# A change to a kernel

A Trainium2 kernel in raw Bass. Each change is traced through the code before it is run; then its result is given, and at the end why.

## The inputs

From the reference program:

~~~python
D_MODEL = 1024
BATCH = 1
SEQ = 1024
DEPTH = 2
DEC_BATCH = 1
DEC_SEQ = 512
PAST_LEN = 128
GRID_W = 64
NA_HEADS = 8
NA_HEAD_DIM = 64
NA_WIN_ROWS = 8
NA_WIN_COLS = 16
NA_W = NA_HEADS * NA_HEAD_DIM
CONV_CH = 512
CONV_WIDTH = 31
MLA_HEADS = 8
MLA_NOPE = 64
MLA_ROPE = 32
MLA_V = 64
Q_LORA = 256
KV_LORA = 128
ROPE_THETA = 10000.0
ATTN_BLOCK = 128
MLA_W = MLA_HEADS * MLA_V
FNET_GROUPS = 4
FNET_GROUP_DIM = 128
FNET_W = FNET_GROUPS * FNET_GROUP_DIM
PLE_DIM = 256
EPS = 1e-6
N_EVEN = (DEPTH + 1) // 2
N_ODD = DEPTH // 2
EVEN_SPLITS = (NA_W, NA_W, NA_W, NA_W, CONV_CH, CONV_CH, CONV_CH)
ODD_SPLITS = (Q_LORA, KV_LORA, MLA_ROPE, MLA_W, FNET_W, FNET_W)
EVEN_IN = sum(EVEN_SPLITS)
ODD_IN = sum(ODD_SPLITS)
kernel_name = "hybrid_natten_conformer_mla_fnet_encoder"
_drawn_inputs = setup_inputs
def setup_inputs(seed: int = 0) -> dict:
    key = jax.random.key(seed)
    ks = jax.random.split(key, 24)
    f32 = jnp.float32
    def nrm(k, shape, fan_in):
        return jax.random.normal(k, shape, f32) * (fan_in ** -0.5)
    def gain(k, shape):
        return 1.0 + 0.02 * jax.random.normal(k, shape, f32)
    return {
        "x_prompt": jax.random.normal(ks[0], (BATCH, SEQ, D_MODEL), f32),
        "x_sample": jax.random.normal(ks[1], (DEC_BATCH, DEC_SEQ, D_MODEL), f32),
        "p_prompt": jax.random.normal(ks[2], (DEPTH, BATCH, SEQ, PLE_DIM), f32),
        "p_sample": jax.random.normal(ks[3], (DEPTH, DEC_BATCH, DEC_SEQ, PLE_DIM), f32),
        "g_pre": gain(ks[4], (DEPTH, D_MODEL)),
        "g_post": gain(ks[5], (DEPTH, D_MODEL)),
        "w_ple": nrm(ks[6], (DEPTH, PLE_DIM, D_MODEL), PLE_DIM),
        "w_ple_gate": nrm(ks[7], (DEPTH, D_MODEL, D_MODEL), D_MODEL),
        "w_in_e": nrm(ks[8], (N_EVEN, D_MODEL, EVEN_IN), D_MODEL),
        "rpb": 0.1 * jax.random.normal(ks[9], (N_EVEN, NA_HEADS, 2 * NA_WIN_ROWS - 1, 2 * NA_WIN_COLS - 1), f32),
        "dw_w": nrm(ks[10], (N_EVEN, CONV_WIDTH, CONV_CH), CONV_WIDTH),
        "dw_b": 0.02 * jax.random.normal(ks[11], (N_EVEN, CONV_CH), f32),
        "cln_g": gain(ks[12], (N_EVEN, CONV_CH)),
        "cln_b": 0.02 * jax.random.normal(ks[13], (N_EVEN, CONV_CH), f32),
        "w_out_e": nrm(ks[14], (N_EVEN, NA_W + CONV_CH, D_MODEL), NA_W + CONV_CH),
        "w_in_o": nrm(ks[15], (N_ODD, D_MODEL, ODD_IN), D_MODEL),
        "q_norm_g": gain(ks[16], (N_ODD, Q_LORA)),
        "kv_norm_g": gain(ks[17], (N_ODD, KV_LORA)),
        "w_uq": nrm(ks[18], (N_ODD, Q_LORA, MLA_HEADS * (MLA_NOPE + MLA_ROPE)), Q_LORA),
        "w_ukv": nrm(ks[19], (N_ODD, KV_LORA, MLA_HEADS * (MLA_NOPE + MLA_V)), KV_LORA),
        "w_out_o": nrm(ks[20], (N_ODD, MLA_W + FNET_W, D_MODEL), MLA_W + FNET_W),
    }
def setup_inputs(seed=0):
    import zlib
    import numpy as np
    out = dict(_drawn_inputs(seed))
    spreads = {}
    factors = {'g_post': 2.951,
     'rpb': 3.265,
     'cln_g': 3.467,
     'cln_b': 3.714,
     'q_norm_g': 8.0,
     'kv_norm_g': 8.0}
    for name, (base, spread) in spreads.items():
        noise = np.random.default_rng([zlib.crc32(name.encode()), seed]).standard_normal(out[name].shape)
        drawn = base * np.exp(spread * noise) if base else spread * noise
        out[name] = __import__('jax').numpy.asarray(drawn.astype(out[name].dtype))
    for name, factor in factors.items():
        out[name] = (out[name] * factor).astype(out[name].dtype)
    return out
~~~

## The kernel

This version passes the check below. Parts that the changes do not touch are left out, as marked.

~~~python
import math
from contextlib import ExitStack
import concourse.bass as bass
from concourse import mybir
import numpy as np
F32 = mybir.dt.float32
F32R = mybir.dt.float32r
ALU = mybir.AluOpType
ACT = mybir.ActivationFunctionType
AX = mybir.AxisListType
P = 128
D = 1024
SEQS = (1024, 512)
TOK = sum(SEQS)
# ... lines 15 to 17 left out
HALF = 512
HEADS = 8
DH = 64
ROPE = 32
PLE = 256
GRID = 64
# ... lines 24 to 38 left out
class Ctx:
# ... lines 40 to 54 left out
    def sem(self, name):
        s = self.nc.alloc_semaphore(name=name)
        self.sems.append(s)
        return s
    def dram(self):
# ... lines 60 to 62 left out
        self.v = d("v_by_window", GRID, 4, TOK // (4 * GRID), HALF)
# ... lines 64 to 83 left out
    def sb(self, name, shape, dt=F32):
        return self.stack.enter_context(self.nc.sbuf_tensor(name, shape, dt))
# ... lines 86 to 93 left out
    def sb(self, name, shape, dt=F32):
        off = -(-self.at // 32) * 32
        self.at = off + 4 * math.prod(shape[1:])
        return self.nc.alloc_sbuf_tensor_at(name, list(shape), dt, offset=off)
# ... lines 98 to 146 left out
def project(g, pe, name, fm, order, psum, unit0, free, done, banks=8, width=HALF, step=None):
    for j in range(12):
# ... lines 149 to 151 left out
        for k in range(KC):
# ... lines 153 to 155 left out
            for a, m in THREE:
                if fm:
                    c, b = order[j]
                    mm = pe.matmul(psum[:, u % banks], w_at(g, name, a, k * HALF + c * P, P),
                                   g.XT[m][:, k, b * 512:(b + 1) * 512], start=i == 0, stop=i == 3 * KC - 1)
                else:
                    mm = pe.matmul(psum[:, u % banks, 0:width], g.XT[a][:, k, j * P:(j + 1) * P],
# ... lines 163 to 168 left out
def in_even(g, na, os):
    nc = g.nc
    names = ["u0", "u1", "q", "v", "k", "ga", "gb"]
    sb = g.region(g.after_rows).sb
# ... lines 173 to 198 left out
    st = ExitStack()
    banks = st.enter_context(nc.psum_tensor("ie_ps", [P, 8, HALF], F32))
    ps, ps_n = banks[:, 0:6], banks[:, 6:8]
    ps_c = [banks[:, 5:7].rearrange("p a c -> p (a c)"), banks[:, 7]]
# ... lines 203 to 205 left out
    ev_act, ev_dve, tanhed = g.sem("ie_ev_act"), g.sem("ie_ev_dve"), g.sem("ie_tanhed")
# ... lines 207 to 217 left out
    U = len(kinds)
    GB, Y0, UB = U - 12, U - 14, 5
    by_act = [0]
    by_dve = [0]
    slot = []
    hi_slot = []
    for kd in kinds:
        by_act.append(by_act[-1] + (kd in ("tanh_u", "copy", "v")))
        by_dve.append(by_dve[-1] + (kd not in ("tanh_u", "v")))
        slot.append(sum(x in ("copy", "gate") for x in kinds[:len(slot)]) if kd in ("copy", "gate") else None)
        hi_slot.append(sum(x in ("copy", "v") for x in kinds[:len(hi_slot)]) if kd in ("copy", "v") else None)
    n_tanh = [sum(x in ("tanh_u", "gate") for x in kinds[:i]) for i in range(U + 1)]
    tanh_used = [by_dve[u + 1 + (kd == "tanh_u")] for u, kd in enumerate(kinds) if kd in ("tanh_u", "gate")]
# ... lines 231 to 247 left out
    g.in_even_evicted = lambda u: (ev_dve, by_dve[u])
    g.in_even_normed = (yrow, 3 * NT)
    g.in_even_stored = [(stored[i], lo_out(i, U)) for i in range(4)]
    SCALE = {"q": DH ** -0.5, "v": 0.5, "k": 1.0}
    def free(pe, u):
        if u >= UB:
            if kinds[u - UB] in ("tanh_u", "v"):
                pe.wait_ge(ev_act, by_act[u - UB + 1])
            else:
                pe.wait_ge(ev_dve, by_dve[u - UB + 1])
# ... lines 258 to 276 left out
    def _(sp):
# ... lines 278 to 288 left out
        for t in range(4):
            load_x(t)
            if t == 1:
                sp.dma_start(g.ident[:], g.c_ident).then_inc(ident_in, 16)
# ... lines 293 to 298 left out
        for u, kd in enumerate(kinds):
# ... lines 300 to 312 left out
            if kd in ("copy", "gate"):
                if u >= GB:
                    sp.wait_ge(mixed, j + 1)
                else:
                    sp.wait_ge(ev_dve, by_dve[u + 1])
# ... lines 318 to 320 left out
            if kd == "v":
                sp.wait_ge(ev_act, by_act[u + 1])
                for i in range(2):
                    sp.dma_start(g.v[:, 2 * j % 4 + i, j // 2, :],
                                 stage_hi[i * GRID:(i + 1) * GRID, hi_slot[u] % 4].bitcast(F32)).then_inc(hi_stored[hi_slot[u] % 4], 16)
            if u - CONV_LAG in conv_end:
                store_conv(conv_end.index(u - CONV_LAG))
            if u == Y0 - 4:
                sp.wait_ge(conv_stored, 16 * 8)
                for i in range(4):
                    sp.wait_ge(hi_stored[i], hi_out(i, U))
# ... lines 332 to 336 left out
                na.load_first_rows(sp)
            if u == GB + 1:
                na.load_first_heads(sp, mm_done, 12 * PIDX["gb"])
    first = lambda part, n: w_at(g, names[0], part, n * QCOLS, QCOLS)
    @g.cur.gpsimd
    def _(pool):
        def mix(j):
            u = GB + j
            pool.wait_ge(urow, j + 1)
            pool.wait_ge(ev_dve, by_dve[u + 1])
# ... lines 347 to 372 left out
        na.first_table(pool)
# ... lines 374 to 381 left out
    def _(act):
        def square(t):
# ... lines 384 to 386 left out
            act.activation(junk, x_at(t), ACT.Square, accum_out=ss[:, t:t + 1]).then_inc(squared, 1)
# ... lines 388 to 393 left out
        def rows_high(v):
            k, b = GROUPS[v]
            act.wait_ge(htr, v + 1)
            act.activation(g.XT[0][:, k, b * 512:(b + 1) * 512], turned_at(v), ACT.Copy, scale=gpre[:, k:k + 1]).then_inc(h_hi, 1)
# ... lines 398 to 406 left out
        for u, kd in enumerate(kinds):
# ... lines 408 to 418 left out
            if Y0 <= u < Y0 + NT:
                t = u - Y0
                act.wait_ge(yrow, 3 * (t + 1))
                if t:
                    act.wait_ge(urow, t)
# ... lines 424 to 429 stand in the diff
                if i >= 2:
                    act.wait_ge(ev_dve, tanh_used[i - 2])
                w = act.activation(th[:, i % 2], ps[:, u % UB], ACT.Tanh, scale=0.5)
                w.then_inc(tanhed if kd == "gate" else ev_act, 1)
            else:
                s, n = hi_slot[u], names[u // 12]
                if s >= 4:
# ... lines 437 to 442 stand in the diff
            dve.wait_ge(scaling, 2 * (b + 1))
            for t in range(4 * b, 4 * b + 4):
                dve.tensor_scalar(x_at(t), x_at(t), ss[:, t:t + 1], None, ALU.mult).then_inc(scaled, 1)
        def rows_low(v):
# ... lines 447 to 458 left out
        def u_unit(u):
# ... lines 460 to 465 left out
            dve.scalar_tensor_tensor(ubuf[:, cc, UOFF[b]:UOFF[b] + 512], th[:, i % 2], 1.0, ps[:, u % UB],
                                     ALU.add, ALU.mult).then_inc(ev_dve, 1)
        def gate_unit(u):
# ... lines 469 to 473 left out
            dve.scalar_tensor_tensor(stage[:, s % 4], th[:, i % 2], 1.0, ps[:, u % UB],
                                     ALU.add, ALU.mult).then_inc(ev_dve, 1)
        def conv_step(cc, s):
            base = 2 * ((TAPS + 1) * cc + s)
            if s == 0:
                dve.wait_ge(ev_dve, by_dve[CONV_IN[cc]])
# ... lines 480 to 493 left out
        def low_unit(u):
# ... lines 495 to 498 left out
            dst, src = by_tile(n, stage[:, sl]), from_rows(n, ps[:, u % UB])
            high = by_tile(n, stage_hi[:, hi_slot[u] % 4].bitcast(F32))
            parts = [(slice(None), slice(None), i) for i in range(4)] if n == "q" else [(slice(None), i) for i in range(2)]
            for at in parts:
                low = dve.scalar_tensor_tensor(dst[at], src[at], SCALE[n], high[at], ALU.mult, ALU.subtract)
            low.then_inc(ev_dve, 1)
# ... lines 505 to 528 left out
        for u, kd in enumerate(kinds):
# ... lines 530 to 533 left out
            if u == GB + 1:
                na.clear_first(dve, mm_done, 12 * PIDX["gb"])
            if u >= 2:
                for v in groups_of(u):
                    if v == 14:
                        scale_rows(2)
                    rows_low(v)
# ... lines 541 to 546 stand in the diff
            for cc, s in tap_plan[u]:
                conv_step(cc, s)
    @g.cur.tensor
    def _(pe):
        def conv_rows(t):
# ... lines 552 to 554 left out
            for c in range(4):
                tr = pe.transpose(ps_n[:, t % 2, c * P:(c + 1) * P], cin[:, t % 2, c * P:(c + 1) * P], g.ident[:])
            tr.then_inc(conv_t, 1)
        def turn_group(v):
# ... lines 559 to 562 left out
            for j in range(4):
                tr = pe.transpose(turned_at(v)[:, j * P:(j + 1) * P], x_at(4 * b + j)[:, k * P:(k + 1) * P], g.ident[:])
            tr.then_inc(htr, 1)
        def step(pe, u, k):
            for v in GROUP_AT.get((u, k), ()):
                turn_group(v)
            if u in first_of:
                pe.wait_ge(h_lo, KC * first_of[u] + k + 1)
# ... lines 571 to 576 stand in the diff
            turn_group(v)
        for i, n in enumerate(names):
            project(g, pe, n, n[0] in "uqk", U_FIRST if i == 0 else U_ORDER if i == 1 else FM_ORDER, ps, 12 * i, before, mm_done, UB,
                    step=step if i == 0 else None)
    st.close()
NG = NT // 2
class Pipeline:
    CREDITS = {"scored": 0, "minned": 2, "exped": 0, "turned": 3, "hi": 0, "lo": 2, "weighed": NG + 1,
              "copied": 1, "back": 2, "inverted": 0, "normed": 1, "prepped": 1}
    def __init__(self, g, name, **credits):
        self.CREDIT = {**self.CREDITS, **credits}
# ... lines 588 to 606 left out
def attention_tail(g, pl, ps_pv, ps_back, pv_sb, sums, rinv, fold, fold_in):
    def act_copy(act, h6, q):
        pl.wait(act, "weighed", h6 + q + 1)
        pl.wait(act, "back", h6 + q - 1)
        act.copy(pv_sb[:, q % 2], ps_pv[:, 0:256]).then_inc(pl["copied"], 1)
# ... lines 612 to 618 left out
    def dve_invert(dve, h6, q):
        dve.reciprocal(rinv[:, q % 2], sums[:, q % NG]).then_inc(pl["inverted"], 1)
    def dve_norm(dve, h6, q, dst):
        pl.wait(dve, "back", h6 + q + 1)
        pl.wait(dve, "inverted", h6 + q + 1)
        dve.tensor_tensor(dst, ps_back[:, 0:P].rearrange("p (a d) -> p a d", a=2),
                          rinv[:, q % 2].rearrange("p (a o) -> p a o", o=1).broadcast_to([P, 2, DH]),
                          ALU.mult).then_inc(pl["normed"], 1)
    return act_copy, pe_back, dve_invert, dve_norm
W0 = (0, 8, 24, 32)
COLTYPE = (0, 1, 1, 2)
NA_T = 12
NA_U = 6
NA_TILE = [(2, cb) for cb in range(4)] + [(b, cb) for cb in range(4) for b in range(2)]
NA_QPOS = [4 * b + cb for b, cb in NA_TILE]
# ... lines 634 to 639 stand in the diff
        self.xt = e[:, 0:1536].rearrange("p (a k) -> p a k", a=3)
        self.T = e[:, 1536:3840].rearrange("p (b a k) -> p b a k", b=2, a=3)
        self.v_raw = e[:, 3840:5376].rearrange("p (w d) -> p w d", d=DH)
        self.rowm = e[:, 5376:6144].rearrange("p (b k) -> p b k", b=2)
        self.K = g.W[0][:, 1, 0:TOK]
        self.Q1 = g.W[0][:, 1, TOK:2 * TOK]
        self.Q2 = g.W[1][:, 1, 0:TOK]
        self.odd_Q2 = g.W[1][:, 1, PAIRCOLS - TOK:PAIRCOLS]
# ... lines 648 to 653 stand in the diff
        self.load_rows(sp, 0)
        sp.dma_start(self.rowm.rearrange("p b k -> p (b k)"), self.g.c_rowm).then_inc(self.rowm_in, 16)
        for w in range(4):
            sp.dma_start(self.v_raw[:, 6 * w:6 * w + 6],
                         self.g.v.rearrange("c r b d -> (c r) b d")[4 * W0[w]:4 * W0[w] + P, :, 0:DH]).then_inc(self.v_in, 16)
    def load_first_heads(self, sp, mm_done, used):
        sp.wait_ge(mm_done, used)
        sp.wait_ge(self.zeroed, 2)
        load_head(self.g, sp, 0, self.K, self.Q1, self.Q2, self.qk_in)
    def clear_first(self, dve, mm_done, used):
        dve.wait_ge(mm_done, used)
        for q in (self.Q2, self.odd_Q2):
            dve.memset(q.bitcast(F32), 0.0).then_inc(self.zeroed, 1)
    def first_table(self, pool):
        pool.wait_ge(self.xt_in, 16)
        pool.wait_ge(self.rowm_in, 16)
        for b in range(2):
            row_masked(pool, self.T[:, b], self.xt, self.rowm, b).then_inc(self.tabled, 1)
def load_head(g, sp, h, K, Q1, Q2, done):
    rows = lambda ap: ap[:, h * DH:(h + 1) * DH, :]
    sp.dma_start(K.bitcast(F32), rows(g.k).rearrange("a d t -> d a t")).then_inc(done, 16)
    sp.dma_start(Q1.bitcast(F32), rows(g.q)[0].rearrange("d (a t) -> d a t", a=1).broadcast_to([DH, 2, TOK])).then_inc(done, 16)
    sp.dma_start(Q2[0:P:2].bitcast(F32), rows(g.q)[1]).then_inc(done, 16)
def row_masked(pool, dst, xt, rowm, b):
    return pool.tensor_tensor(dst, xt[:, :, P * (1 - b):P * (4 - b)],
                              rowm[:, b].rearrange("p (a k) -> p a k", a=1).broadcast_to([P, 3, 384]), ALU.add)
def natten(g, even, rows, os):
    nc = g.nc
    with ExitStack() as st:
        region = g.region(g.base)
        sb = lambda name, shape, dt=F32: region.sb("na_" + name, shape, dt)
        rowm = even.rowm
        xt = [even.xt, sb("xt", [P, 3, 512])[:]]
        T = [even.T, sb("table", [P, 2, 3, 384])[:]]
        Q1 = [even.Q1, sb("q_hi", [P, TOK], F32R)[:]]
        Q2 = [even.Q2, even.odd_Q2]
        K = [even.K, sb("k", [P, TOK], F32R)[:]]
# ... lines 691 to 704 stand in the diff
        v_in, attn_out = sem("v_in"), [sem("attn_out0"), sem("attn_out1")]
# ... lines 706 to 712 stand in the diff
        def prompt(u):
            return u % NA_U >= 2
        def chunks(u):
            return 3 if prompt(u) else 2
        @g.block("natten").sync
        def _(sp):
            def load_qk(h):
                if h >= 2:
                    sp.wait_ge(scored, NA_T * (h - 1))
                load_head(g, sp, h, K[h % 2], Q1[h % 2], Q2[h % 2], qk_in[h % 2])
            def load_xt(h):
                if h >= 2:
                    sp.wait_ge(minned, NA_T * (h - 2) + 4)
                    sp.wait_ge(first_tabled if h == 2 else tabled, 2 if h == 2 else 2 * (h - 2))
                sp.dma_start(xt[h % 2].rearrange("p a k -> p (a k)"), g.xt3[h]).then_inc(xt_in[h % 2], 16)
            def load_v(hp):
# ... lines 729 to 731 left out
                for w in range(4):
                    sp.dma_start(vraw[:, 6 * w:6 * w + 6, cols],
                                 g.v.rearrange("c r b d -> (c r) b d")[4 * W0[w]:4 * W0[w] + P, :, hp * P:(hp + 1) * P][:, :, cols]).then_inc(v_in, 16)
            def store(hp):
                sp.wait_ge(normed, 2 * NA_U * (hp + 1))
# ... lines 737 to 765 left out
        def _(pool):
            def table(h):
                s = h % 2
                pool.wait_ge(xt_in[s], 16 * (h // 2 + 1))
                if h >= 2:
                    pool.wait_ge(minned, NA_T * (h - 1))
                for b in range(2):
                    row_masked(pool, T[s][:, b], xt[s], rowm, b).then_inc(tabled, 1)
            def split_v(h):
                s = h % 2
                raw = vraw[:, :, s * DH:s * DH + DH] if h else even.v_raw
                if h == 0:
                    pool.wait_ge(even.v_in, 64)
# ... lines 779 to 781 left out
                if h >= 2:
                    pool.wait_ge(weighed, NA_U * (h - 1))
# ... lines 784 to 795 left out
            for i, n in enumerate(quarters("out0_a")):
                pool.wait_ge(scored, NA_T * (HEADS - 1 if i < 2 else HEADS))
                split_quarter(g, pool, n)
        @g.cur.tensor
        def _(pe):
            def scores(j):
                h, i = j // NA_T, j % NA_T
# ... lines 803 to 812 stand in the diff
                pe.matmul(dst, Q1[s][:, q:q + P], keys, start=True, stop=False)
                pe.matmul(dst, Q2[s][:, q:q + P], keys, start=False, stop=True).then_inc(scored, 1)
            def turn(j):
# ... lines 816 to 826 stand in the diff
                pe.wait_ge(lo, u + 1)
                if i in (0, 2):
                    pe.wait_ge(vsplit, 4 * h + 2 + i)
# ... lines 830 to 836 stand in the diff
                    for part in range(2):
                        for c in range(n):
                            mm = pe.matmul(ps_pv[:, u % 2, a * P:(a + 1) * P], PT[part][:, u % 2, a * n + c], V[:, h % 2, first + c],
                                           start=part + c == 0, stop=part == 1 and c == n - 1)
# ... lines 841 to 847 stand in the diff
                if 0 <= u - 3 < NPAIRS:
                    weigh(u - 3)
        @g.cur.scalar
        def _(act):
# ... lines 852 to 858 stand in the diff
                if u >= 2:
                    act.wait_ge(weighed, u - 1)
                n = chunks(u) * P
                act.copy(PT[0][:, u % 2, 0:2 * chunks(u)].rearrange("p (a c) k -> p a (c k)", a=2), ps_t[:, u % 2, :, 0:n]).then_inc(hi, 1)
            def scale_low(u):
                act.wait_ge(weighed, u + 1)
                act.wait_ge(inverted, u + 1)
                if u >= 2:
                    act.wait_ge(normed, u - 1)
                for a in range(2):
                    done = act.activation(pv_lo[:, u % 2, a], weighted(u, a, 1), ACT.Copy, scale=rinv[:, u % 3, a:a + 1])
# ... lines 870 to 876 stand in the diff
                if u >= 3:
                    scale_low(u - 3)
        @g.cur.vector
        def _(dve):
            def minimum(j):
                h, i = j // NA_T, j % NA_T
                s, (b, cb), n = h % 2, NA_TILE[i], NA_KEYS[i]
                if i == 0:
                    dve.wait_ge(xt_in[s], 16 * (h // 2 + 1))
                if i == 4:
                    dve.wait_ge(first_tabled if h == 0 else tabled, 2 * max(h, 1))
# ... lines 888 to 894 stand in the diff
                n = chunks(u) * P
                at = lambda part: PT[part][:, u % 2, 0:2 * chunks(u)].rearrange("p (a c) k -> p a (c k)", a=2)
                dve.tensor_tensor(at(1), ps_t[:, u % 2, :, 0:n], at(0).bitcast(F32), ALU.subtract).then_inc(lo, 1)
            def invert(u):
                dve.wait_ge(exped, 2 * u + 2)
                if u >= 3:
                    dve.wait_ge(normed, u - 2)
                dve.reciprocal(rinv[:, u % 3], sums[:, u % NA_U]).then_inc(inverted, 1)
            def norm(u):
                h, i = u // NA_U, u % NA_U
# ... lines 905 to 910 left out
                        dve.wait_ge(*done)
                for a in range(2):
                    done = dve.scalar_tensor_tensor(out[:, hp % 2, NA_QPOS[2 * i + a], h % 2 * DH:h % 2 * DH + DH], weighted(u, a, 0),
                                                    rinv[:, u % 3, a:a + 1], pv_lo[:, u % 2, a], ALU.mult, ALU.add)
# ... lines 915 to 921 stand in the diff
                if u >= 4:
                    norm(u - 4)
                if 0 <= u - 2 < NPAIRS:
                    invert(u - 2)
        g.end()
def rows_turned(pe, src, dst, ident, n):
    for k in range(n):
        tr = pe.transpose(dst[:, k * P:(k + 1) * P], src[:, k * P:(k + 1) * P], ident)
    return tr
class OutRows:
# ... lines 932 to 936 left out
        before = len(g.sems)
        sem = lambda n: g.sem(f"op{l}_{n}")
# ... lines 939 to 947 left out
    def load_side(self, sp, t):
        if self.l:
            dst, src = self.side(t).rearrange("p (c t) -> p c t", c=4), self.g.dmix[:, :, t * P:(t + 1) * P].rearrange("c p t -> p c t")
        else:
            dst, src = self.side(t), tiles_of(self.g.gate_b, t)
        sp.dma_start(dst, src).then_inc(self.side_in[t % 4], 16)
# ... lines 954 to 988 left out
        sem = lambda n: g.sem(pre + n)
# ... lines 990 to 1016 left out
def out_proj(g, l, rows, ple):
# ... lines 1018 to 1020 left out
    with ExitStack() as st:
# ... lines 1022 to 1024 left out
        sb = lambda name, shape, dt=F32: region.sb(pre + name, shape, dt)
# ... lines 1026 to 1029 left out
        ps = st.enter_context(nc.psum_tensor(pre + "ps", [P, 8, HALF], F32))
        sem = lambda n: g.sem(pre + n)
        gpost_in, mixed = sem("gpost_in"), sem("mixed")
        turned, mm_done = sem("turned"), sem("mm")
# ... lines 1034 to 1049 left out
        def turn_x1(pe, t):
# ... lines 1051 to 1055 left out
            rows_turned(pe, inb[:, t % 2, 2:4].rearrange("p a c -> p (a c)"), full_at(t), g.ident[:], 8).then_inc(turned, 1)
        def split_hi(act, t):
            act.wait_ge(turned, TURNS + t + 1)
# ... lines 1059 to 1062 left out
        def _(sp):
# ... lines 1064 to 1070 left out
            def load_side(t):
                if t >= 8 or l == 0:
                    if l == 0:
                        sp.wait_ge(turned, turn("side", t - 4))
# ... lines 1075 to 1120 left out
        def _(pool):
            def mix_a(t):
                s = t % 2
                pool.wait_ge(rows_in[s], 32 * (t // 2 + 1))
                if t >= 2:
                    pool.wait_ge(turned, turn("main", t - 2))
# ... lines 1127 to 1145 left out
        def _(act):
            def half_hi(kind, t):
# ... lines 1148 to 1151 left out
                else:
                    act.wait_ge(turned, turn(kind, t))
                    src = half_at(kind, t)
                act.copy(g.XT[0][:, k0:k0 + 4, t * P:(t + 1) * P], src.rearrange("p (k c) -> p k c", c=P)).then_inc(hi, 1)
            def evict(t):
# ... lines 1157 to 1162 left out
                act.activation(src, src, ACT.Square, accum_out=ss[:, 0, t:t + 1]).then_inc(squared, 1)
# ... lines 1164 to 1174 left out
            for step in range(NT + 2):
                if step < NT:
                    act.wait_ge(mm_done, NT + step + 1)
                    act.wait_ge(squared, NT + step)
                    act.activation(ost[:, 0], product_at(NT + step), ACT.Square, accum_out=ss[:, 1, step:step + 1]).then_inc(squared, 1)
# ... lines 1180 to 1182 left out
        def _(dve):
# ... lines 1184 to 1197 left out
            for step in range(NT + 2):
                if step < NT:
# ... lines 1200 to 1204 left out
                    if t >= 2:
                        dve.wait_ge(x1_stored[s], 16 * (t // 2))
                        dve.wait_ge(turned, TURNS + t - 1)
# ... lines 1208 to 1214 left out
        def _(pe):
            def products(c, t, ks, last):
                name = f"out{l}_" + "ab"[c]
                for k in ks:
                    if t == 0 and k % 2 == 0:
                        pe.wait_ge(g.w_ready, QBASE[PIDX[name]] + k // 2 + 1)
                    for a, m in THREE:
                        mm = pe.matmul(product_at(c * NT + t), g.XT[a][:, k, t * P:(t + 1) * P], w_at(g, name, m, k * HALF, HALF),
                                       start=k + a + m == 0, stop=k == KC - 1 and a == 1)
                if last:
                    mm.then_inc(mm_done, 1)
            def turn_side(t):
# ... lines 1227 to 1231 left out
                rows_turned(pe, rows.side(t), half_at("side", t), g.ident[:], 4).then_inc(turned, 1)
            def side_half(t):
# ... lines 1234 to 1236 left out
                products(0, t, range(2), False)
                if t == LEAD - 1:
                    turn_main(0)
                products(0, t, range(2, 4), False)
            def turn_main(t):
# ... lines 1242 to 1244 left out
                rows_turned(pe, mix[:, t % 2], half_at("main", t), g.ident[:], 4).then_inc(turned, 1)
# ... lines 1246 to 1249 left out
            for t in range(NT):
# ... lines 1251 to 1253 left out
                products(0, t, range(4, KC), True)
# ... lines 1255 to 1258 left out
            for step in range(NT):
# ... lines 1260 to 1263 left out
                products(1, step, range(KC), True)
# ... lines 1265 to 1268 left out
def gate(g, l, ple, od, os, spent):
    nc = g.nc
    pre = f"gt{l}_"
    dst = g.x2 if l == 0 else g.y
    with ExitStack() as st:
        region = g.region(OP_ROWS)
        sb = lambda name, shape, dt=F32: region.sb(pre + name, shape, dt)
# ... lines 1276 to 1282 left out
        ps_p = st.enter_context(nc.psum_tensor(pre + "ps_p", [P, 2, HALF], F32))
        ps = st.enter_context(nc.psum_tensor(pre + "ps", [P, 2, HALF], F32))
        ps_t = st.enter_context(nc.psum_tensor(pre + "ps_t", [P, 2, D], F32))
        sem = lambda n: g.sem(pre + n)
# ... lines 1287 to 1289 left out
        h_rows, turned, copied = sem("h_rows"), sem("turned"), sem("copied")
        U, AHEAD = 2 * NT, 8
# ... lines 1292 to 1294 left out
        def copy_h(act, t):
            act.wait_ge(turned, t + 1)
            act.copy(od.rows[:, :, t * P:(t + 1) * P], ps_t[:, t % 2].rearrange("p (k c) -> p k c", c=P)).then_inc(copied, 1)
        def turn_h(pe, v):
# ... lines 1299 to 1301 left out
            rows_turned(pe, h[:, v % 2], ps_t[:, v % 2], g.ident[:], 8).then_inc(turned, 1)
        g.copy_h, g.turn_h = copy_h, turn_h
        @g.block(pre + "phase").sync
        def _(sp):
# ... lines 1306 to 1318 left out
            def load_x2a(t):
                sp.wait_ge(stored[t % 3], 16 * (t // 3 + 1))
                if t >= 2:
                    sp.wait_ge(turned, t - 1)
# ... lines 1323 to 1325 left out
            for u in range(U):
# ... lines 1327 to 1342 left out
                sp.dma_start(tiles_of(dst, t)[:, c * HALF:(c + 1) * HALF], x2[:, u % 3]).then_inc(stored[u % 3], 16)
                if l == 0 and c == 1:
                    load_x2a(t)
            for i in range(3):
                sp.wait_ge(stored[i], 16 * U // 3)
# ... lines 1348 to 1380 left out
        def _(act):
            for done in g.x1_out:
                act.wait_ge(*done)
            for u in range(U + 3):
                if u == 1:
                    g.split_x1(act, NT - 1)
                if u < U:
# ... lines 1388 to 1392 left out
                    act.activation(th[:, u % 2], ps[:, u % 2], ACT.Tanh, scale=0.5).then_inc(tanhed, 1)
                if l == 0 and 1 <= u <= U:
                    v = u - 1
                    act.wait_ge(x2_rows, 2 * (v + 1))
                    act.activation(th[:, v % 2], x2[:, v % 3], ACT.Square, accum_out=ss[:, v // NT, v % NT:v % NT + 1]).then_inc(squared, 1)
# ... lines 1398 to 1408 left out
        def _(dve):
            def h_row(t):
# ... lines 1411 to 1415 left out
                if t >= 2:
                    dve.wait_ge(turned, t - 1)
# ... lines 1418 to 1509 left out
        self.S = {"S2": at(73728, "s2", 4, HTOK), "S4": at(86016, "s4", 4, HTOK), "S3": at(98304, "s3", 4, HTOK)}
# ... lines 1511 to 1516 left out
        sem = lambda n: g.nc.alloc_semaphore(name="io_" + n)
# ... lines 1518 to 1551 left out
class OddSums:
    SLICES, EARLY = 8, 6
    def __init__(self, g):
        self.g = g
        self.raw_in, self.summed, self.stored = [g.nc.alloc_semaphore(name="os_" + n) for n in ("raw_in", "summed", "stored")]
    def load(self, sp, s, w_ready):
# ... lines 1558 to 1561 left out
        for c in range(2):
            src = self.g.wall[WALL.index(ODD_PAIRS[group][c])].rearrange("p (r c) -> p r c", r=2)[:, :, k * HALF:(k + 1) * HALF]
            sp.dma_start(self.g.raw_tiles[:, c:c + 3:2], src).then_inc(self.raw_in, 16)
# ... lines 1565 to 1576 left out
    def store(self, sp, s):
        group, k = divmod(s, 4)
        sp.wait_ge(self.summed, 4 * (s + 1))
        dst = self.g.odd_sums[group, :, :, k * HALF:(k + 1) * HALF].rearrange("t p c -> p t c")
        sp.dma_start(dst, self.g.raw_tiles[:]).then_inc(self.stored, 16)
# ... lines 1582 to 1584 left out
def in_odd(g, od):
# ... lines 1586 to 1588 left out
    st = ExitStack()
    stage, th, rope, ss, tmp, latg = od.stage, od.th, od.rope, od.ss, od.tmp, od.latg
    la = Latents(g)
    ps = st.enter_context(nc.psum_tensor("io_ps", [P, 6, HALF], F32))
    ps_t = st.enter_context(nc.psum_tensor("io_ps_t", [P, 2, HALF], F32))
    junk = ps_t[:, 0]
    sem = lambda n: g.sem("io_" + n)
    copied, taken, tanhed, gated, squared, pooled, latent_ops = (
        sem("copied"), sem("taken"), sem("tanhed"), sem("gated"), sem("squared"), sem("pooled"), sem("latent_ops"))
    consts_in, turned, hi, kr_copied = sem("consts_in"), sem("turned"), sem("lat_hi"), sem("kr_copied")
    sums = {n: sem("sum_" + n) for n in ("S1", "S2", "S3", "S4")}
# ... lines 1600 to 1610 left out
    def bank(N):
# ... lines 1612 to 1748 left out
    def _(act):
        def squares(o):
            t = lat_tile(o)
            for i, (a, b) in enumerate(((0, NQ), (NQ, R0))):
# ... lines 1753 to 1755 left out
                act.activation(junk[:, a:b], stage[:, o % 4, a:b], ACT.Square, scale=(b - a) ** -0.5,
                               accum_out=ss[:, t, i:i + 1]).then_inc(squared, 1)
# ... lines 1758 to 1762 left out
        def high(t):
            act.wait_ge(turned, t + 1)
            act.wait_ge(od.lo, ODD_G1 + (1 if t < HT else 5) * HT)
            for k in range(3):
                act.activation(la.L[0][:, k, t * P:(t + 1) * P], ps_t[:, t % 2, k * P:(k + 1) * P], ACT.Copy,
                               scale=latg[:, k:k + 1]).then_inc(hi, 1)
# ... lines 1769 to 1905 left out
    def _(pe):
        def turn(t):
# ... lines 1908 to 1913 left out
            for k in range(4):
                n = min(P, LATS - k * P)
                tr = pe.transpose(ps_t[0:n, t % 2, k * P:(k + 1) * P], od.lat[:, t % 4, k * P:k * P + n], g.ident[:])
# ... lines 1917 to 1959 left out
        sb = lambda name, shape, dt=F32: region.sb("ml_" + name, shape, dt)
# ... lines 1961 to 1963 left out
        self.K = [sb("k_hi", [P, 2, TOK], F32R), sb("k_lo", [P, 2, TOK], F32R)]
# ... lines 1965 to 1985 left out
class FirstScores:
# ... lines 1987 to 1990 left out
        sb = lambda name, shape, dt=F32: region.sb("mla_" + name, shape, dt)
        self.S = sb("s", [P, 2, 2 * HALF])
        self.PT = [sb("pt_hi", [P, 2, 8, 256], F32R), sb("pt_lo", [P, 2, 8, 256], F32R)]
        self.pv, self.out = sb("pv", [P, 2, 256]), sb("out", [P, NT, HALF])
        self.mins, self.sums = sb("min", [P, 3]), sb("sums", [P, NG, 2])
        self.rinv, self.fold = sb("rinv", [P, 2, 2]), sb("fold", [P, DH])
        self.pl = Pipeline(g, "mla", minned=0, exped=2)
    def products(self, pe, bank, t, s):
        for half in range(KEYS[t][1] // 4):
            k0 = KEYS[t][0] * P + half * 512
            for a, m in THREE:
                mm = pe.matmul(bank[:, half * 512:(half + 1) * 512], self.ml.Q[a][:, s, t * P:(t + 1) * P],
                               self.ml.K[m][:, s, k0:k0 + 512], start=a + m == 0, stop=a == 1)
        mm.then_inc(self.pl["scored"], 1)
    def reduce(self, dve, bank, j):
        dve.tensor_reduce(self.mins[:, j % 3:j % 3 + 1], bank[:, 0:KEYS[j % NT][1] * P], AX.X, ALU.min).then_inc(self.pl["minned"], 1)
    def exponents(self, act, bank, j):
        w = KEYS[j % NT][1] * P
        act.activation(self.S[:, j % 2, 0:w], bank[:, 0:w], ACT.Exp, bias=self.mins[:, j % 3:j % 3 + 1], scale=-1.0,
                       accum_out=self.sums[:, j % NT // 2, j % 2:j % 2 + 1]).then_inc(self.pl["exped"], 1)
def latent_fnet(g, la, ml, fs):
    nc = g.nc
    st = ExitStack()
    at = g.region(ml.end).sb
    NS = 5
# ... lines 2016 to 2034 left out
    ps = st.enter_context(nc.psum_tensor("la_ps", [P, 4, HALF], F32))
    ps_a, ps_b = ps[:, 0:2], ps[:, 2:4]
    L = la.L
    sem = lambda n: g.sem("la_" + n)
    scale_in, mm_done, by_act, by_dve, stored = sem("scale_in"), sem("mm"), sem("by_act"), sem("by_dve"), [sem(f"stored{i}") for i in range(NS)]
    sem = lambda n: g.sem("fn_" + n)
# ... lines 2041 to 2060 left out
    FIRST = 13
# ... lines 2062 to 2067 left out
    def _(sp):
# ... lines 2069 to 2086 left out
        for i, (kind, n) in enumerate(groups):
            evacuated(sp, 3 * i + 2)
            src = stage[i % NS][:]
            if kind == "v":
                dst = g.vv[3 * n * P:(3 * n + 3) * P, :].rearrange("(t p) c -> p t c", p=P)
                src = src.rearrange("p (t c) -> p t c", c=HALF)
            elif kind == "k":
                dst = g.kn[2 * n:2 * n + 2].rearrange("h d t -> (h d) t")
            else:
                dst = g.qs[n]
# ... lines 2097 to 2128 left out
    def _(dve):
# ... lines 2130 to 2156 left out
        def unfold(c, i):
# ... lines 2158 to 2161 left out
            S = S2[(c + 1) % 2]
# ... lines 2163 to 2212 left out
    def _(act):
# ... lines 2214 to 2240 left out
        for i, (kind, n) in enumerate(groups):
# ... lines 2242 to 2247 left out
            if kind != "q":
                if i >= NS:
                    act.wait_ge(stored[i % NS], 16 * (i // NS))
                for j in range(3):
                    u = 3 * i + j
                    act.wait_ge(mm_done, u + 1)
                    act.activation(stage[i % NS][:, j * 512:(j + 1) * 512], ps[:, u % 4], ACT.Copy,
                                   scale=0.5 if kind == "v" else 1.0).then_inc(by_act, 1)
# ... lines 2256 to 2278 left out
    def _(pe):
# ... lines 2280 to 2297 left out
        def tokens(c, i, e):
# ... lines 2299 to 2306 left out
            dst, done = ((ps_a, a_mm), (ps_b, b_mm))[e]
# ... lines 2308 to 2383 left out
def mla(g, ml, fs, bl, wb):
    nc = g.nc
    with ExitStack() as st:
        S, PT, pv_sb, out, mins, sums, rinv, fold, pl = fs.S, fs.PT, fs.pv, fs.out, fs.mins, fs.sums, fs.rinv, fs.fold, fs.pl
        ps_s = st.enter_context(nc.psum_tensor("mla_ps_s", [P, 2, 2 * HALF], F32))
        ps_t = st.enter_context(nc.psum_tensor("mla_ps_t", [P, 2, HALF], F32))
        ps_pv = st.enter_context(nc.psum_tensor("mla_ps_pv", [P, HALF], F32))
# ... lines 2391 to 2444 left out
        def _(pe):
# ... lines 2446 to 2453 left out
            def turn(h, j, b):
# ... lines 2455 to 2458 left out
                for i in range(4):
                    tr = pe.transpose(ps_t[:, q % 2, i * P:(i + 1) * P], S[:, j % 2, (4 * b + i) * P:(4 * b + i + 1) * P], g.ident[:])
# ... lines 2461 to 2517 left out
        def _(dve):
            pl.give(dve, "lo", "normed")
            def minimum(h, j):
                pl.wait(dve, "scored", h * NT + (j + 1))
                fs.reduce(dve, ps_s[:, j % 2], j)
# ... lines 2523 to 2529 left out
            def body(h, steps, live):
                for step in steps:
                    if live(step) and not (isinstance(h, int) and h == 0 and step < fs.TILES):
                        minimum(h, step)
                    if step % 2 == 0 and live(step - 8):
                        q = (step - 8) // 2
                        dst = out[:, 2 * (q % NG):2 * (q % NG) + 2, bass.ds(h * DH + q // NG * DH, DH)]
# ... lines 2537 to 2558 left out
NU = 7 * HT
RING, AHEAD = 6, 5
# ... lines 2561 to 2577 left out
        sem = lambda n: g.sem("bl_" + n)
        self.side_in, self.main_copied, self.copied = [sem("side_in0"), sem("side_in1")], sem("main_copied"), sem("copied")
        self.hi, self.lo, self.mm = sem("hi"), sem("lo"), sem("mm")
        self.sums = {n: sem("sum_" + n) for n in ("S1", "S2", "S3", "S4")}
# ... lines 2582 to 2645 left out
        sem = lambda n: g.sem("wb_" + n)
# ... lines 2647 to 2708 left out
def out_and_gate(g, bl, wb):
# ... lines 2710 to 2712 left out
    with ExitStack() as st:
        ps_e = st.enter_context(nc.psum_tensor("og_ps_e", [P, 2, HALF], F32))
        ps = st.enter_context(nc.psum_tensor("og_ps", [P, 4, HALF], F32))
        ps_t = st.enter_context(nc.psum_tensor("og_ps_t", [P, 2, HALF], F32))
        turned_at = lambda t: (ps_t if t >= HT or t % 2 else ps_e)[:].rearrange("p a c -> p (a c)")
        sem = lambda n: g.sem("og_" + n)
        gate_in, mixed, main_turned = [sem("gate_in0"), sem("gate_in1")], sem("mixed"), sem("main_turned")
        u_copied, taken, squared, pooled = sem("u_copied"), sem("taken"), sem("squared"), sem("pooled")
        gpost_in, x_in, x1_rows, x1_stored, turned = sem("gpost_in"), [sem(f"x_in{i}") for i in range(3)], sem("x1_rows"), [sem(f"x1_stored{i}") for i in range(3)], sem("turned")
# ... lines 2722 to 2851 left out
        def _(act):
# ... lines 2853 to 2875 left out
            for N in range(N_ALL + 1):
# ... lines 2877 to 2885 left out
                if N < HT or NU <= N < NU + HT or NU + 2 * HT <= N < NU + 3 * HT:
# ... lines 2887 to 2889 left out
                    dst = bl.u[:, N] if N < HT else bl.o11[:, N - NU] if N < NU + HT else saved(N - NU - 2 * HT)
# ... lines 2891 to 3065 left out
def build(nc, io, phases=99):
    with ExitStack() as stack:
# ... lines 3068 to 3077 left out
        g.raw_tiles = g.region(raw_at).sb("w_raw_tiles", [P, 4, HALF])
        g.ident = g.sb("ident", [P, P])
# ... lines 3080 to 3096 left out
        def even_layer():
            even, os = EvenHeads(g), OddSums(g)
# ... lines 3099 to 3164 left out
    for ct, cb in ((0, 0), (1, 1), (2, 3)):
# ... lines 3166 to 3205 left out
~~~

## The check

Each version is built for the chip and then run in the instruction-level simulator with its race detector on. The run must end, and the outputs must be finite and agree with the reference within bounds. A version can fail by a data race, a semaphore race, a deadlock, NaN or inf, wrong values, a read of memory that it has not written, or a refusal by the build. The simulator fills memory that was never written with NaN and refuses most reads of bytes that still belong to an earlier tile.

## Change 1, to the kernel above

~~~diff
--- before.py
+++ after.py
@@ -424,6 +424,9 @@
                 act.activation(thy, yb[t % 3], ACT.Tanh, scale=2.0).then_inc(y_tanhed, 1)
             if kd == "u":
                 continue
+            if u == U - 1:
+                for j in range(2):
+                    na.exponents(act, j)
             act.wait_ge(mm_done, u + 1)
             if kd in ("tanh_u", "gate"):
                 i = n_tanh[u]
@@ -437,6 +440,7 @@
                     act.wait_ge(hi_stored[s % 4], hi_out(s % 4, u))
                 dst = stage_hi[:, s % 4].bitcast(F32) if kd == "v" else stage_hi[:, s % 4]
                 act.activation(by_tile(n, dst), from_rows(n, ps[:, u % UB]), ACT.Copy, scale=SCALE[n]).then_inc(ev_act, 1)
+        na.exponents(act, 2)
     @g.cur.vector
     def _(dve):
         def scale_rows(b):
@@ -541,6 +545,9 @@
             if kd == "u":
                 u_unit(u)
             elif kd == "gate":
+                if u == U - 1:
+                    for j in range(na.FIRST):
+                        na.minimum(dve, banks[:, j % 2], j)
                 gate_unit(u)
             elif kd == "copy":
                 low_unit(u)
@@ -571,6 +578,10 @@
         def before(pe, u):
             if Y0 <= u < Y0 + NT:
                 conv_rows(u - Y0)
+            if u == U - 1:
+                for j in range(2):
+                    pe.wait_ge(ev_dve, by_dve[U - 3 + j])
+                    na.products(pe, banks[:, j], j)
             free(pe, u)
         pe.wait_ge(ident_in, 16)
         for v in range(4):
@@ -634,6 +645,7 @@
 NA_KEYS = [3 if b < 2 else 2 for b, cb in NA_TILE]
 NA_KEY0 = (0, 1, 4)
 class EvenHeads:
+    FIRST = 3
     def __init__(self, g):
         self.g = g
         e = g.early
@@ -648,6 +660,31 @@
         sem = lambda n: g.sem("na_" + n)
         self.qk_in, self.xt_in, self.v_in, self.rowm_in = sem("qk_in0"), sem("xt_in0"), sem("v_in0"), sem("rowm_in")
         self.zeroed, self.tabled = sem("zeroed0"), sem("tabled0")
+        self.S = g.raw_tiles
+        self.mins, self.tick = e[:, 6144:6147], e[:, 6147:6150]
+        self.sums = e[:, 6150:6150 + 2 * NA_U].rearrange("p (u a) -> p u a", a=2)
+        self.scored, self.minned, self.exped = sem("scored"), sem("minned"), sem("exped")
+    def products(self, pe, bank, j):
+        if j == 0:
+            pe.wait_ge(self.qk_in, 16 * 3)
+        (b, cb), n, q = NA_TILE[j], NA_KEYS[j], NA_QPOS[j] * P
+        keys = self.K.rearrange("p (r k) -> p r k", k=4 * GRID)[:, NA_KEY0[b]:NA_KEY0[b] + n, 4 * W0[cb]:4 * W0[cb] + P]
+        dst = bank[:, 0:P * n].rearrange("p (r k) -> p r k", k=P)
+        pe.matmul(dst, self.Q1[:, q:q + P], keys, start=True, stop=False)
+        pe.matmul(dst, self.Q2[:, q:q + P], keys, start=False, stop=True).then_inc(self.scored, 1)
+    def minimum(self, dve, bank, j):
+        if j == 0:
+            dve.wait_ge(self.xt_in, 16)
+        n = P * NA_KEYS[j]
+        dve.wait_ge(self.scored, j + 1)
+        dve.memset(self.tick[:, j:j + 1], 0.0)
+        dve.tensor_tensor_reduce(self.S[:, j, 0:n], bank[:, 0:n], self.xt[:, COLTYPE[NA_TILE[j][1]], P:3 * P], -1.0, 3e38, ALU.add, ALU.min,
+                                 self.mins[:, j:j + 1]).then_inc(self.minned, 1)
+    def exponents(self, act, j):
+        n = P * NA_KEYS[j]
+        act.wait_ge(self.minned, j + 1)
+        act.activation(self.S[:, j, 0:n], self.S[:, j, 0:n], ACT.Exp, bias=self.mins[:, j:j + 1], scale=-1.0,
+                       accum_out=self.sums[:, j // 2, j % 2:j % 2 + 1]).then_inc(self.exped, 1)
     def load_rows(self, sp, h):
         sp.dma_start(self.xt.rearrange("p a k -> p (a k)"), self.g.xt3[h]).then_inc(self.xt_in, 16)
     def load_first_rows(self, sp):
@@ -691,14 +728,14 @@
         vraw = sb("v_raw", [P, 24, P])
         V = sb("v", [P, 2, 24, P], F32R)
         S = sb("s", [P, 3, 384])
+        s_at = lambda j, n: (even.S[:, j] if j < even.FIRST else S[:, j % 3])[:, 0:n]
         PT = [sb("pt_hi", [P, 2, 6, P], F32R), sb("pt_lo", [P, 2, 6, P], F32R)]
         pv_lo = sb("pv_lo", [P, 2, 2, DH])
         out = sb("out", [P, 2, NT, P])
-        mins, tick = sb("min", [P, 3]), sb("tick", [P, 3])
-        sums, rinv = sb("sums", [P, NA_U, 2]), sb("rinv", [P, 3, 2])
+        mins, tick, sums, rinv = even.mins, even.tick, even.sums, sb("rinv", [P, 3, 2])
         ps_s = st.enter_context(nc.psum_tensor("na_ps_s", [P, 2, HALF], F32))
+        ps_pv = st.enter_context(nc.psum_tensor("na_ps_pv", [P, 2, HALF], F32))
         ps_t = st.enter_context(nc.psum_tensor("na_ps_t", [P, 2, 2, HALF], F32))
-        ps_pv = st.enter_context(nc.psum_tensor("na_ps_pv", [P, 2, HALF], F32))
         sem = lambda n: g.sem("na_" + n)
         qk_in, xt_in = [even.qk_in, sem("qk_in1")], [even.xt_in, sem("xt_in1")]
         QK_IN = 16 * 3
@@ -706,7 +743,7 @@
         tabled, vsplit = sem("tabled"), sem("vsplit")
         first_tabled = even.tabled
         projected = g.in_even_mm(84)
-        scored, minned, exped, turned = sem("scored"), sem("minned"), sem("exped"), sem("turned")
+        scored, minned, exped, turned = even.scored, even.minned, even.exped, sem("turned")
         hi, lo, weighed, scaled, inverted, normed = [sem(n) for n in ("hi", "lo", "weighed", "scaled", "inverted", "normed")]
         weighted = lambda u, a, part: ps_pv[:, u % 2, a * P + part * DH:a * P + (part + 1) * DH]
         NTILES, NPAIRS = HEADS * NA_T, HEADS * NA_U
@@ -803,10 +840,7 @@
                 s, (b, cb), n = h % 2, NA_TILE[i], NA_KEYS[i]
                 if i == 0:
                     pe.wait_ge(qk_in[s], QK_IN * (h // 2 + 1))
-                if j < 2:
-                    pe.wait_ge(*g.in_even_evicted(81 + j))
-                else:
-                    pe.wait_ge(minned, j - 1)
+                pe.wait_ge(minned, j - 1)
                 keys = K[s].rearrange("p (r k) -> p r k", k=4 * GRID)[:, NA_KEY0[b]:NA_KEY0[b] + n, 4 * W0[cb]:4 * W0[cb] + P]
                 q = NA_QPOS[i] * P
                 dst = ps_s[:, j % 2, 0:P * n].rearrange("p (r k) -> p r k", k=P)
@@ -816,11 +850,13 @@
                 u, a = j // 2, j % 2
                 pe.wait_ge(exped, j + 1)
                 if j == 0:
-                    pe.wait_ge(*g.in_even_evicted(84))
+                    pe.wait_ge(*g.in_even_evicted(80))
+                if j == 2:
+                    pe.wait_ge(*g.in_even_normed)
                 if a == 0 and u >= 2:
                     pe.wait_ge(lo, u - 1)
                 for c in range(chunks(u)):
-                    tr = pe.transpose(ps_t[:, u % 2, a, c * P:(c + 1) * P], S[:, j % 3, c * P:(c + 1) * P], g.ident[:])
+                    tr = pe.transpose(ps_t[:, u % 2, a, c * P:(c + 1) * P], s_at(j, (c + 1) * P)[:, c * P:], g.ident[:])
                 tr.then_inc(turned, 1)
             def weigh(u):
                 h, i = u // NA_U, u % NA_U
@@ -830,7 +866,7 @@
                 if u >= 2:
                     pe.wait_ge(normed, u - 1)
                 else:
-                    pe.wait_ge(*g.in_even_normed)
+                    pe.wait_ge(*g.in_even_evicted(83 + u))
                 n = chunks(u)
                 for a in range(2):
                     first = 6 * (i - 2) + a if prompt(u) else 6 * (2 * i + a) + 4
@@ -841,7 +877,7 @@
                 mm.then_inc(weighed, 1)
             for u in range(NPAIRS + 3):
                 for a in range(2):
-                    if u < NPAIRS:
+                    if 2 <= 2 * u + a < NTILES:
                         scores(2 * u + a)
                     if 0 <= u - 1 < NPAIRS:
                         turn(2 * (u - 1) + a)
@@ -852,7 +888,7 @@
             def exp(j):
                 act.wait_ge(minned, j + 1)
                 n = P * NA_KEYS[j % NA_T]
-                act.activation(S[:, j % 3, 0:n], S[:, j % 3, 0:n], ACT.Exp, bias=mins[:, j % 3:j % 3 + 1], scale=-1.0,
+                act.activation(s_at(j, n), s_at(j, n), ACT.Exp, bias=mins[:, j % 3:j % 3 + 1], scale=-1.0,
                                accum_out=sums[:, j // 2 % NA_U, j % 2:j % 2 + 1]).then_inc(exped, 1)
             def high(u):
                 act.wait_ge(turned, 2 * u + 2)
@@ -870,7 +906,7 @@
                 done.then_inc(scaled, 1)
             for u in range(NPAIRS + 3):
                 for a in range(2):
-                    if u < NPAIRS:
+                    if even.FIRST <= 2 * u + a < NTILES:
                         exp(2 * u + a)
                 if 0 <= u - 1 < NPAIRS:
                     high(u - 1)
@@ -888,7 +924,7 @@
                 dve.wait_ge(scored, j + 1)
                 dve.memset(tick[:, j % 3:j % 3 + 1], 0.0)
                 tab = xt[s][:, COLTYPE[cb], P:3 * P] if b == 2 else T[s][:, b, COLTYPE[cb]]
-                dve.tensor_tensor_reduce(S[:, j % 3, 0:P * n], ps_s[:, j % 2, 0:P * n], tab, -1.0, 3e38, ALU.add, ALU.min,
+                dve.tensor_tensor_reduce(s_at(j, P * n), ps_s[:, j % 2, 0:P * n], tab, -1.0, 3e38, ALU.add, ALU.min,
                                          mins[:, j % 3:j % 3 + 1]).then_inc(minned, 1)
             def low(u):
                 dve.wait_ge(hi, u + 1)
@@ -915,7 +951,7 @@
                 done.then_inc(normed, 1)
             for u in range(NPAIRS + 4):
                 for a in range(2):
-                    if u < NPAIRS:
+                    if even.FIRST <= 2 * u + a < NTILES:
                         minimum(2 * u + a)
                 if 0 <= u - 2 < NPAIRS:
                     low(u - 2)
~~~

### Trace

1. The hunks, in order.
 - ACT, in_even: at u == U-1 it runs exponents 0 and 1 before the last tanh. After the loop it runs exponents(2).
 - DVE, in_even: at u == U-1 it runs minimum 0..2 on banks 0, 1, 0 before gate_unit.
 - PE, in_even: before unit U-1 it runs products 0 and 1 into banks 0 and 1.
 - EvenHeads: FIRST = 3, S = g.raw_tiles, mins/tick/sums at columns 6144..6162 of g.early, and the semaphores scored, minned, exped with their methods.
 - natten: s_at, shared mins/tick/sums, ps_pv placed before ps_t, and the three semaphores shared.
 - PE, natten: scores loses its eviction wait and starts at j = 2; turn waits evicted(80) and then normed; weigh waits evicted(83 + u).
 - ACT and DVE, natten: exp and minimum start at j = 3.

2. Unit numbers. Seven names of 12 units give U = 84, so U-1 = 83, GB = 72, Y0 = 70. With UB = 5, units 79..83 sit in banks 4, 0, 1, 2, 3.

3. Are banks 0 and 1 free for products? The PE waits `ev_dve, by_dve[U - 3 + j]`. For j = 0 this is by_dve[81], which counts units 0..80, and unit 80 held bank 0. For j = 1 it is by_dve[82], which covers unit 81 in bank 1. The gate eviction on DVE follows the ACT tanh of the same unit, so both readers are done. Unit 83 then uses bank 3, and no later unit returns to 0 or 1. The removed waits evicted(81 + j) are the same values. Closed.

4. Does DVE deadlock on `dve.wait_ge(self.scored, j + 1)` with j = 2? in_even issues only two products. The third must come from natten's scores(2).
 - PE after products 0 and 1: free(83) needs the eviction of unit 78, which lies far behind.
 - PE then runs unit 83 and enters natten. At u = 0 the guard `2 <= 2 * u + a` skips both tiles, and turn and weigh are out of range. At u = 1, a = 0, scores(2) comes before turn(0) and waits minned >= 1, met by DVE's minimum(0).
 - So scored reaches 3, DVE finishes minimum(2), and gate_unit(83) follows.
 This needs no barrier between the blocks. The earlier natten code waited on in_even evictions by semaphore; g.block itself is left out.

5. ACT side. At u = 83 exponents(0) and (1) wait minned 1 and 2, set by DVE before gate_unit(83). Before that, DVE needs only the tanh of unit 82, which ACT issued earlier. ACT then issues tanh 83, which gate_unit(83) needs. exponents(2) waits minned 3. PE's turn(0) waits exped 1, with ACT already past it. No cycle appears.

6. Bank 0 is rewritten by scores(2). `pe.wait_ge(minned, j - 1)` gives minned >= 1, so minimum(0) has read it. For j = 3 the value is 2, freeing bank 1. At the far end, j = 95 waits 94. Closed.

7. New PSUM placement, if the three tensors take banks in allocation order: ps_s 0-1, ps_pv 2-3, ps_t 4-7.
 - turn(0) writes bank 4, last held by unit 79; evicted(80) is by_dve[80], covering it.
 - turn(1) writes bank 5, outside the units and part of ps_c. The convolution is stored before the `conv_stored` wait at Y0-4, ahead of the cin rows that conv_rows transposes, so PE is ordered after it as far as the names show.
 - turn(2) and (3) write banks 6 and 7, which conv_rows used through ps_n. The wait moved to j == 2 is in_even_normed, yrow at 36, covering all 12 tiles.
 - weigh(0) writes bank 2, unit 82: evicted(83). weigh(1) writes bank 3, unit 83: evicted(84).
 All the waits match the new layout. The Trainium skill's PSUM page makes any two engines on one bank and quadrant a collision; these waits separate them.

8. Operands. For h = 0 the first four tiles are b = 2, NA_KEYS = 2, n = 256. The xt slice P:3P is 256 wide. Keys rows 4:6 of six exist. exponents writes sums[j // 2, j % 2], matching natten's index. In turn, `s_at(j, (c + 1) * P)[:, c * P:]` is 128 wide. Q1, Q2 and K are the views natten already multiplied; the qk_in wait at 48 covers the three loads, which SP issues at GB + 1 without needing unit 83. xt_in 16 covers the table. All are SBUF or PSUM operands of DVE, ACT and PE, legal there.

9. Reuse of the mins slot and sb S. natten's minimum(3) writes mins[0]. It waits scored 4, and scores(3) is issued by PE after turn(0), which waited exped 1. The TensorE page states that matmuls complete in program order, so scored 4 implies turn(0) and exponents(0) are done. The order is scores(2), turn(0), scores(3), turn(1), scores(4), turn(2), so scores(j) always follows turn(j-3). S slot j % 3 for j >= 3 is safe the same way.

10. Semaphore counts: scored receives 2 increments from in_even's PE and 94 from natten, total 96. minned and exped receive 3 + 93 each. The pool and SP thresholds such as NA_T * (h - 1) are unaltered. Each has one incrementing engine, in order. No semaphore is added net, since three moved.

11. Storage. Is g.early wide enough for 6162 columns? Its definition is left out; the shown views ended at 6144. Is raw_tiles free from unit 83 until turn(2)? Its last weight splits precede the gb matmuls through w_ready. OddSums also loads and stores raw_tiles, and both in_even and natten receive os, but their calls are left out. S has no printed wait on os.stored. This stays open; if a slice is in flight, it would be a data race.

12. Weighing. Every printed bank, semaphore and slot closes, including the odd-looking scored 3 wait. The riskiest new access is DVE's write of even.S in raw_tiles, whose ordering against OddSums lies in unprinted code. For PSUM, the riskiest is weigh(1) into bank 3, closed by evicted(84). A pass is the forecast, with a race on raw_tiles the main alternative.

Verdict before the run: it passes the check (chance of passing: 60 in 100).

### Result

The version read memory that it had not written, or went out of bounds.

~~~text
RuntimeError: Attempt to read data for psum tensor ie_ps (id: 1) accessed memory that's potentially conflicting with
  - na_ps_s (line 736, 
~~~

## Trying a fix

The message, cut after line 736, says that a read through ie_ps met bytes conflicting with na_ps_s; line 736 belongs to na_ps_s. In in_even, DVE runs minimum(2) on `banks[:, j % 2]`, so ie_ps bank 0, after scored 3. But in_even's PE issues only products 0 and 1. The third increment comes from natten's scores(2), which writes bank 0 through na_ps_s, so the read always uses the wrong tensor. `FIRST = 3` beside `range(2)` on PE, and the guard starting at 2, set this off. The write and the read need one tensor. Products 2 moves into in_even after unit 83, behind minned 1, and natten starts at FIRST. Placed before unit 83 it would hold that unit back. The other printed in_even reads are evictions, whose banks natten takes after their waits.

~~~diff
--- before.py
+++ after.py
@@ -590,4 +590,6 @@
             project(g, pe, n, n[0] in "uqk", U_FIRST if i == 0 else U_ORDER if i == 1 else FM_ORDER, ps, 12 * i, before, mm_done, UB,
                     step=step if i == 0 else None)
+        pe.wait_ge(na.minned, 1)
+        na.products(pe, banks[:, 0], 2)
     st.close()
 NG = NT // 2
@@ -878,5 +880,5 @@
             for u in range(NPAIRS + 3):
                 for a in range(2):
-                    if 2 <= 2 * u + a < NTILES:
+                    if even.FIRST <= 2 * u + a < NTILES:
                         scores(2 * u + a)
                     if 0 <= u - 1 < NPAIRS:
~~~

Bank 0 is now written and read through ie_ps for tile 2; na_ps_s first writes with scores(3), in bank 1, after minned 2. PE keeps its order: unit 83, products 2, turn(0), scores(3), so DVE's wait for scored 3 ends without a cycle, and scored still totals 96. The remaining risk is a second fault: raw_tiles may still be used by OddSums or weight loads, or columns 6144 to 6162 of g.early may overlap something. A pass is more likely than not. Chance of passing: 70 in 100.

The patched version passed the check.

The run confirms that tile 2 needed one tensor for its write and read; it was not run on a chip. PE's order is unchanged, so the patch quiets the check and gives up no part of the change. "The other printed in_even reads are evictions" is false: minimum(0) and minimum(1) also read `ie_ps`, in banks 0 and 1, and the minned waits cover them.

## Why change 1 failed

The deciding rule is the one that the message shows: most reads through one tensor of bytes that another tensor now holds are refused, this one among them. The check states it for bytes that still belong to an earlier tile. Before the change, each natten score tile was written and read through `ps_s`, and the eviction waits came before its first writes.

On a chip (not run) the harm does not appear: if both names start at the same bank, as the message suggests, the bytes are the right product, and scored 3 orders the read after the matmul. Only the checker objects.

The trace in hindsight. Step 4 went wrong. It saw that "The third must come from natten's scores(2)" and tested only for deadlock, never asking under which name DVE would read. The check stated beforehand that most reads of bytes that still belong to an earlier tile are refused, which was reason to ask; here the bytes belonged to the later tensor. Step 6 followed bank 0's reuse and treated the two names as one.

Step 12 called the scored 3 wait odd-looking and closed it, then put the risk on `raw_tiles`; the patched version keeps that use of `raw_tiles`, and the check raised nothing there. Step 7 said the convolution is stored before the `conv_stored` wait, but that wait sits on SP, and its link to turn(1)'s PE write was inferred from names. Step 10's count of 2 + 94 on scored is right for the failing version; the patch makes it 3 + 93.

To carry over. When work is moved across two phases that allocate the same PSUM banks under different tensor names, pair each read with its write by name as well as by bank and semaphore; here a loop of three readers faced a loop of two writers.
